# A change to a kernel

A Trainium2 kernel in Tile for eight cores. Each change is traced through the code before it is run; then its result is given, and at the end why.

## The inputs

From the reference program:

~~~python
D_MODEL = 1024
BATCH = 1
SEQ = 512
DEPTH = 2
CHUNK = 64
N_MIXERS = 4
Q_BLOCK = 128
EPS = 1e-6
SUBLN_EPS = 1e-5
NEG = -1e30
N_BUCKETS = 32
MAX_DISTANCE = 128
N_ATT_HEADS = 8
DA_HEADS = N_ATT_HEADS
DA_DIM = D_MODEL // (2 * DA_HEADS)
DA_VDIM = 2 * DA_DIM
CONV_WIDTH = 31
SA_HEADS = N_ATT_HEADS
SA_DIM = D_MODEL // SA_HEADS
SA_LATENT = 256
IDX_HEADS = 8
IDX_DIM = 64
TOPK_MAX = 256
SA_QBLOCK = 64
SA_IN = D_MODEL + SA_LATENT + IDX_HEADS * IDX_DIM + IDX_DIM + IDX_HEADS
SG_CHUNK = 128
SG_WIDTH = 2 * D_MODEL
SG_GROUPS = 8
FFN_DIM = 2816
FFN_CONV = 3
kernel_name = "hybrid_streaming_interleaved_trunk"
~~~

The reference program's inputs, by name, type and shape, before any split over the cores:

~~~text
x: bfloat16 [1, 512, 1024]
c: bfloat16 [1, 1024]
rel_table: bfloat16 [32, 8]
ada_w: bfloat16 [2, 1024, 6144]
ada_b: bfloat16 [2, 6144]
norm_g: bfloat16 [2, 2, 1024]
final_g: bfloat16 [1024]
da_w_in: bfloat16 [1, 1024, 3072]
da_lam: bfloat16 [1, 4, 64]
da_subln_g: bfloat16 [1, 128]
da_w_out: bfloat16 [1, 1024, 1024]
cv_w_pw1: bfloat16 [1, 1024, 2048]
cv_b_pw1: bfloat16 [1, 2048]
cv_w_dw: bfloat16 [1, 31, 1024]
cv_b_dw: bfloat16 [1, 1024]
cv_ln_g: bfloat16 [1, 1024]
cv_ln_b: bfloat16 [1, 1024]
cv_w_pw2: bfloat16 [1, 1024, 1024]
cv_b_pw2: bfloat16 [1, 1024]
sa_w_in: bfloat16 [0, 1024, 1864]
sa_kv_g: bfloat16 [0, 256]
sa_w_uk: bfloat16 [0, 256, 8, 128]
sa_w_uv: bfloat16 [0, 256, 8, 128]
sa_w_out: bfloat16 [0, 1024, 1024]
sg_w_in: bfloat16 [0, 1024, 4096]
sg_b_in: bfloat16 [0, 4096]
sg_ln_g: bfloat16 [0, 2048]
sg_ln_b: bfloat16 [0, 2048]
sg_w_s: bfloat16 [0, 8, 128, 128]
sg_b_s: bfloat16 [0, 8, 128]
sg_w_out: bfloat16 [0, 2048, 1024]
sg_b_out: bfloat16 [0, 1024]
ff_w_up: bfloat16 [2, 1024, 5632]
ff_w_dw: bfloat16 [2, 3, 5632]
ff_b_dw: bfloat16 [2, 5632]
ff_w_down: bfloat16 [2, 2816, 1024]
~~~

## The kernel

This version passes the check below. Parts that the changes do not touch are left out, as marked.

~~~python
import numpy as np
import concourse.bass as bass
from concourse import mybir
BF = mybir.dt.bfloat16
F32 = mybir.dt.float32
I32 = mybir.dt.int32
F16 = mybir.dt.float16
ACTF = mybir.ActivationFunctionType
OP = mybir.AluOpType
AX = mybir.AxisListType
GROUPS = [list(range(8))]
NEG = -1e30
LAM0 = 0.2
MW = (128, 128, 96)
# ... lines 15 to 32 left out
RS = -5.0 / 16.0
def kernel(tc, ins, outs):
# ... lines 35 to 37 left out
    pid = nc.sync.partition_id()
    oh_dram = nc.inline_tensor(_onehot().astype(ml_dtypes.bfloat16), name="bucket_onehot")
    fv_dram = nc.dram_tensor("fv_scratch", [1, 640], BF)
    eng = {mybir.EngineType.PE, mybir.EngineType.Activation, mybir.EngineType.DVE, mybir.EngineType.SP, mybir.EngineType.Pool}
    with tc.sbuf_pool(name="wp", bufs=1) as wp, tc.sbuf_pool(name="work", bufs=2) as sp, \
            tc.psum_pool(name="ps", bufs=5) as pp, tc.psum_pool(name="po", bufs=1) as pop, \
            tc.psum_pool(name="pb", bufs=2) as pbp, tc.manual_schedule(engines=eng):
        def load(dst, src):
            nc.sync.dma_start(out=dst, in_=src)
        def psum():
            return pp.tile([128, 512], F32, name="ps")
        def psumb(dt=BF):
            return pbp.tile([128, 1024], dt, name="pb")
        def bc(ap, n):
            return ap.unsqueeze(2).to_broadcast([ap.shape[0], ap.shape[1], n])
        def bck(ap):
            return ap.unsqueeze(1).to_broadcast([128, 8, ap.shape[1]])
# ... lines 55 to 60 stand in the diff
        load(vrow[V_NG:V_NG + 32], ins["norm_g"][:, :, :].rearrange("l n (k p) -> (l n k) p", p=128))
        tabc = wp.tile([32, 1], BF, name="tabc")
# ... lines 63 to 96 stand in the diff
            small = [(vrow2[V_BD:V_BD + 1], ins["cv_b_dw"][:, :]), (cwr[:], ins["cv_w_dw"][0])]
            for off, nm in ((V_FG, "final_g"), (V_LG, "cv_ln_g"), (V_LB, "cv_ln_b"), (V_PB2, "cv_b_pw2")):
                src = ins[nm][:] if nm == "final_g" else ins[nm][0]
                small.append((vrow2[off:off + 8], src.rearrange("(k p) -> k p", p=128)))
            for i in range(2):
                small.append((vrow2[V_B1 + i:V_B1 + i + 1], ins["cv_b_pw1"][:, bass.ds(pid * 128 + 1024 * i, 128)]))
            for l in range(2):
# ... lines 104 to 119 stand in the diff
            dn = wp.tile([128, 3, 1024], BF, name=f"wdn{l}", tag=("wdn0", "win")[l])
            wup.append(up)
            wdn.append(dn)
            for k in range(0, 8, 2):
                for g in range(2):
                    load(up[:, k:k + 2, g], ins["ff_w_up"][l, 128 * k:128 * k + 256, bass.ds(pid * 352 + 2816 * g, 352)]
                         .rearrange("(k p) c -> p k c", p=128))
            for m in range(3):
                load(dn[:MW[m], m], ins["ff_w_down"][l, 128 * m:128 * m + MW[m]])
        pw1 = wp.tile([128, 8, 2, 128], BF, name="pw1")
        pw2 = wp.tile([128, 8, 1024], BF, name="pw2")
        def load_rest1():
            nc.vector.memset(ada[1][0:1, 0, 0, 0:2], 0.0)
            for jj in range(3):
                for k0 in (0, 4):
# ... lines 135 to 140 stand in the diff
        nc.vector.memset(warm[:], 0.0)
        ident = wp.tile([128, 128], BF, name="ident")
        nc.gpsimd.memset(ident[:], 0.0)
        nc.gpsimd.affine_select(out=ident[:], in_=ident[:], compare_op=OP.not_equal, fill=1.0, base=0,
                                pattern=[[-1, 128]], channel_multiplier=1)
        identh = wp.tile([128, 128], F16, name="identh")
        nc.vector.tensor_copy(identh[:], ident[:])
        anti = wp.tile([128, 128], BF, name="anti")
        nc.gpsimd.memset(anti[:], 0.0)
        nc.gpsimd.affine_select(out=anti[:], in_=anti[:], compare_op=OP.not_equal, fill=1.0, base=-127,
                                pattern=[[1, 128]], channel_multiplier=1)
        ones = wp.tile([128, 128], BF, name="ones")
        nc.vector.memset(ones[:], 1.0 / 1024.0)
        e_hi = float(np.float32(1024e-6).astype(ml_dtypes.bfloat16))
# ... lines 155 to 159 left out
        def warm_pe(n):
            ps = psum()
            for _ in range(n):
                nc.tensor.matmul(ps[:, 0:256], warm[:, 0:128], warm[:], start=True, stop=True)
        pv = psumb()
        nc.tensor.transpose(pv[:, 0:NV1], vrow[:], ident[:NV1, :NV1])
# ... lines 166 to 168 left out
        nc.scalar.activation(cth[:], vT[:, V_C:V_C + 8], ACTF.Tanh, scale=0.5)
# ... lines 170 to 173 left out
        mods = {}
        def allgather(mine, every, pat, stream):
            with tc.collective(replica_groups=GROUPS, shared_outs=[every], sems=1, stream=stream) as cc:
                (r,) = cc.sems
                inc = cc.remote_dma_broadcast_einops(every, mine, remote_sem=r, repeat=pat)
                cc.wait_inc(r, inc, acquire=[every])
        def alltoall(mine, every, pat, stream):
            with tc.collective(replica_groups=GROUPS, shared_outs=[every], sems=1, stream=stream) as cc:
                (r,) = cc.sems
                inc = cc.remote_dma_broadcast_einops(every, mine, remote_sem=r, rearrange=pat)
                cc.wait_inc(r, inc, acquire=[every])
        def ada_part(l, jjs, tag):
            n = len(jjs)
            ps = psum()
            for i, jj in enumerate(jjs):
                for a in range(2):
                    c0 = 2 * i + a
                    for k in range(8):
                        nc.tensor.matmul(ps[:, c0:c0 + 1], ada[l][:, k, jj, 128 * a:128 * a + 128], cact[:, k:k + 1],
                                         start=(k == 0), stop=(k == 7))
            mine = wp.tile([128, n, 2], F32, name=f"am{tag}")
            bias = vT[:, V_AB:V_AB + 12].rearrange("p (a x) -> p x a", a=2)[:, 3 * l + jjs[0]:3 * l + jjs[0] + n]
            nc.vector.tensor_tensor(out=mine[:], in0=ps[:, 0:2 * n].rearrange("p (j c) -> p j c", c=2), in1=bias, op=OP.add)
            ev = wp.tile([128, n, 16], F32, name=f"ae{tag}")
            allgather(mine[:], ev[:].rearrange("p j (r c) -> p j r c", c=2), "R p j c -> S p j R c", "ada")
            for i, jj in enumerate(jjs):
                mods[(l, 2 * jj)] = ev[:, i, 0:8]
                mods[(l, 2 * jj + 1)] = ev[:, i, 8:16]
        def gain(l, which):
            sc = mods[(l, 1 if which == 0 else 4)]
            a = wp.tile([128, 8], F32, name=f"gain{l}{which}")
            o = V_NG + (l * 2 + which) * 8
            nc.vector.scalar_tensor_tensor(out=a[:], in0=sc, scalar=1.0, in1=vT[:, o:o + 8], op0=OP.add, op1=OP.mult)
            return a[:]
        def rsq(ms, n):
            y0 = sp.tile([128, n], F32, name=f"rs_y{n}")
            nc.vector.tensor_scalar(out=y0[:].bitcast(I32), in0=ms.bitcast(I32), scalar1=-0.5, scalar2=1597463007.0,
                                    op0=OP.mult, op1=OP.add)
            t = sp.tile([128, n], F32, name=f"rs_t{n}")
            nc.vector.tensor_tensor(out=t[:], in0=y0[:], in1=y0[:], op=OP.mult)
            nc.vector.tensor_tensor(out=t[:], in0=t[:], in1=ms, op=OP.mult)
            v = sp.tile([128, n], F32, name=f"rs_v{n}")
            nc.vector.scalar_tensor_tensor(out=v[:], in0=t[:], scalar=-4.2, in1=t[:], op0=OP.add, op1=OP.mult)
            nc.vector.scalar_tensor_tensor(out=v[:], in0=v[:], scalar=7.0, in1=t[:], op0=OP.add, op1=OP.mult)
            nc.vector.scalar_tensor_tensor(out=v[:], in0=v[:], scalar=-7.0, in1=y0[:], op0=OP.add, op1=OP.mult)
# ... lines 219 to 226 stand in the diff
            scr = sp.tile([128, 1024], BF, name="xscr", bufs=2)
            nc.scalar.activation(scr[:], xt[:, 2 * h], ACTF.Square, accum_out=ssq[:, 0:1])
            scr2 = sp.tile([128, 1024], BF, name="xscr", bufs=2)
            nc.vector.scalar_tensor_tensor(out=scr2[:], in0=xt[:, 2 * h + 1], scalar=1.0, in1=xt[:, 2 * h + 1],
                                           op0=OP.mult, op1=OP.mult, accum_out=ssq[:, 1:2])
            ms = wp.tile([128, 2], F32, name=f"xms{h}")
            nc.vector.tensor_scalar(out=ms[:], in0=ssq[:], scalar1=1.0 / 1024, scalar2=1e-6, op0=OP.mult, op1=OP.add)
            r = rsq(ms[:], 2)
            dgr = wp.tile([128, 2, 128], F16, name=f"dgr{h}")
            for i in range(2):
                nc.vector.tensor_scalar(out=dgr[:, i], in0=identh[:], scalar1=r[:, i:i + 1], scalar2=None, op0=OP.mult)
            return dgr
        def x_tr(h, dgr):
            pss = []
            for kk in range(4):
                ps = psum()
                for k in range(2):
                    for i in range(2):
                        nc.tensor.matmul(ps[:, 256 * k + 128 * i:256 * k + 128 * i + 128],
                                         xt[:, 2 * h + i, 128 * (2 * kk + k):128 * (2 * kk + k) + 128], dgr[:, i],
                                         start=True, stop=True)
# ... lines 248 to 257 stand in the diff
        qT = wp.tile([128, 512], F16, name="qT")
# ... lines 259 to 275 stand in the diff
        oR = [wp.tile([128, 8, 32], BF, name=f"oR{h}") for h in range(2)]
        att = {}
# ... lines 278 to 295 stand in the diff
            w = 128 * (i + 1)
            es, sm = att[i]
            rs = sp.tile([128, 2], F32, name="rs")
            nc.vector.reciprocal(rs[:], sm[:])
            nc.vector.tensor_tensor(out=rs[:, 1:2], in0=rs[:, 1:2], in1=nlam[:], op=OP.mult)
            p1 = sp.tile([128, 512], F16, name="p1")
            nc.vector.tensor_scalar(out=p1[:, 0:w], in0=es[0][:, 0:w], scalar1=rs[:, 0:1], scalar2=None, op0=OP.mult)
            p = sp.tile([128, 512], F16, name="p")
            nc.vector.scalar_tensor_tensor(out=p[:, 0:w], in0=es[1][:, 0:w], scalar=rs[:, 1:2], in1=p1[:, 0:w],
                                           op0=OP.mult, op1=OP.add)
            att[i] = p
        def tp(i):
            h, ii = i // 2, i % 2
            w = 128 * (i + 1)
            p = att[i]
            if ii == 0:
                opsum[h] = (pop.tile([128, 512], F32, name="po"), sp.tile([128, 2], F32, name="ossq"))
            ops, ossq = opsum[h]
            pb = psumb(F16)
            for kb in range(i + 1):
                nc.tensor.transpose(pb[:, 128 * kb:128 * kb + 128], p[:, 128 * kb:128 * kb + 128], identh[:])
            pT = sp.tile([128, 512], F16, name="pT")
            nc.scalar.copy(pT[:, 0:w], pb[:, 0:w])
            for kb in range(i + 1):
                nc.tensor.matmul(ops[:, 128 * ii:128 * ii + 128], pT[:, 128 * kb:128 * kb + 128], vv[:, kb],
                                 start=(kb == 0), stop=(kb == i))
            scr = sp.tile([128, 128], BF, name="oscr")
            nc.scalar.activation(scr[:], ops[:, 128 * ii:128 * ii + 128], ACTF.Square, accum_out=ossq[:, ii:ii + 1])
        def subln(h):
            ops, ossq = opsum[h]
            ms = sp.tile([128, 2], F32, name="oms")
            nc.vector.tensor_scalar(out=ms[:], in0=ossq[:], scalar1=1.0 / 128, scalar2=1e-5, op0=OP.mult, op1=OP.add)
            r = rsq(ms[:], 2)
            on = sp.tile([128, 2, 128], F16, name="on")
            for ii in range(2):
                nc.vector.tensor_scalar(out=on[:, ii], in0=ops[:, 128 * ii:128 * ii + 128], scalar1=r[:, ii:ii + 1],
                                        scalar2=None, op0=OP.mult)
            att["on"] = on
        def o_send(h):
            on = att["on"]
            pb = psumb(F16)
            for ii in range(2):
                nc.tensor.transpose(pb[:, 128 * ii:128 * ii + 128], on[:, ii], identh[:])
            nc.vector.tensor_scalar(out=oT[h][:], in0=pb[:, 0:256], scalar1=sg8[:, 0:1], scalar2=None, op0=OP.mult)
            alltoall(oT[h][:].rearrange("p (s j) -> p s j", s=8), oR[h][:], "R p S j -> S p R j", f"s{h}")
        def proj_tok(w, rhs, g, h):
            ps = psum()
            for m in range(8):
                for r in range(8):
                    nc.tensor.matmul(ps[:, 32 * m:32 * m + 32], w[:, r, 128 * m:128 * m + 128], rhs[:, r],
                                     start=(r == 0), stop=(r == 7))
            t = sp.tile([128, 8, 32], F32, name="rt")
            nc.vector.tensor_tensor(out=t[:], in0=ps[:, 0:256].rearrange("p (m j) -> p m j", m=8), in1=bc(g, 32), op=OP.mult)
            nc.vector.tensor_tensor(out=xo[h][:], in0=xo[h][:], in1=t[:], op=OP.add)
        nst = {}
        def norm_a(h, a):
            xa = sp.tile([128, 8, 32], F32, name="xa")
            nc.gpsimd.tensor_tensor(out=xa[:], in0=xo[h][:], in1=bc(a, 32), op=OP.mult)
            sq = sp.tile([128, 8, 32], BF, name="sq")
            nc.scalar.activation(sq[:], xo[h][:], ACTF.Square)
            nst[h] = (xa, sq)
        def norm_b(h, s, name, dt=F16):
            xa, sq = nst[h]
            ps = psum()
            nc.tensor.matmul(ps[:, 0:32], ones[:], epsr[:], start=True, stop=False)
            for k in range(8):
                nc.tensor.matmul(ps[:, 0:32], ones[:], sq[:, k], start=False, stop=(k == 7))
            r = rsq(ps[:, 0:32], 32)
            dst = sp.tile([128, 8, 32], dt, name="hm")
            if s is None:
                nc.vector.tensor_tensor(out=dst[:], in0=xa[:], in1=bck(r[:]), op=OP.mult)
            else:
                nc.vector.tensor_tensor(out=xa[:], in0=xa[:], in1=bck(r[:]), op=OP.mult)
                nc.vector.tensor_tensor(out=dst[:], in0=xa[:], in1=bc(s, 32), op=OP.add)
# ... lines 370 to 376 stand in the diff
        def up(h, l, ht, q):
            m, g = q // 2, q % 2
            mw = MW[m]
            if q == 0:
# ... lines 381 to 387 stand in the diff
                                 scale=dT[:mw, q, 3 * l + 2:3 * l + 3])
            nc.vector.scalar_tensor_tensor(out=t[:mw], in0=ps[:mw, 1:257], scalar=dT[:mw, q, 3 * l + 1:3 * l + 2],
                                           in1=t[:mw], op0=OP.mult, op1=OP.add)
            o = sp.tile([128, 256], BF, name=f"cvo{g}")
            nc.vector.scalar_tensor_tensor(out=o[:mw], in0=ps[:mw, 0:256], scalar=dT[:mw, q, 3 * l:3 * l + 1],
                                           in1=t[:mw], op0=OP.mult, op1=OP.add)
            cvs[(h, q)] = o
        def silu(h, m):
            mw = MW[m]
            sg = sp.tile([128, 256], BF, name="sg")
            nc.scalar.activation(sg[:mw], cvs[(h, 2 * m)][:mw], ACTF.Silu)
            cvs[("sg", h)] = sg
        def hmul(h, m):
            mw = MW[m]
            nc.vector.tensor_tensor(out=cvs[("hid", h)][:mw, m], in0=cvs[("sg", h)][:mw], in1=cvs[(h, 2 * m + 1)][:mw], op=OP.mult)
        def down(h, l, g, part):
            hid = cvs[("hid", h)]
            if part == 0:
                cvs[("dn", h)] = [psum() for _ in range(4)]
                for m in range(8):
                    for kt in range(2):
                        nc.tensor.matmul(cvs[("dn", h)][m // 2][:, 256 * (m % 2):256 * (m % 2) + 256],
# ... lines 410 to 430 stand in the diff
            ps = psum()
            for r in range(8):
# ... lines 433 to 448 stand in the diff
            for k in range(8):
                nc.tensor.matmul(pa[:, 0:256], pw1[:, k, 0], ht[:, k, o:o + 256], start=(k == 0), stop=(k == 7))
            t = sp.tile([128, 256], F32, name="glt", tag="cvt0")
            nc.scalar.activation(t[:], pg[:, 0:256], ACTF.Tanh, bias=bgh[:, 0:1], scale=0.5)
            av = sp.tile([128, 256], F32, name="gla", tag="cvt1")
            nc.vector.tensor_scalar(out=av[:], in0=pa[:, 0:256], scalar1=vT2[:, V_B1:V_B1 + 1], scalar2=None, op0=OP.add)
            nc.vector.scalar_tensor_tensor(out=gb[:, 30 + 256 * h:286 + 256 * h], in0=t[:], scalar=1.0, in1=av[:], op0=OP.add, op1=OP.mult)
        def conv(h, t0, t1):
            if t0 == 0:
                cvs[("pc", h)] = pop.tile([128, 512], F32, name="po")
            pc = cvs[("pc", h)]
            for tap in range(t0, t1):
                nc.tensor.matmul(pc[:, 0:256], dg[:, tap], gb[:, 256 * h + tap:256 * h + tap + 256], start=(tap == 0), stop=(tap == 30))
# ... lines 462 to 464 left out
            nc.vector.tensor_scalar(out=cb[:], in0=pc[:, 0:256], scalar1=vT2[:, V_BD:V_BD + 1], scalar2=None, op0=OP.add)
            alltoall(cb[:].rearrange("p (s j) -> p s j", s=8), cR[h][:], "R p S j -> S p R j", f"s{h}")
        def ln(h):
            sq = sp.tile([128, 8, 32], BF, name="sq")
            nc.scalar.activation(sq[:], cR[h][:], ACTF.Square)
            ps = psum()
            for k in range(8):
                nc.tensor.matmul(ps[:, 0:32], ones[:], cR[h][:, k], start=(k == 0), stop=(k == 7))
            for k in range(8):
                nc.tensor.matmul(ps[:, 32:64], ones[:], sq[:, k], start=(k == 0), stop=(k == 7))
            mu = sp.tile([128, 32], F32, name="mu")
            nc.vector.tensor_copy(mu[:], ps[:, 0:32])
            xc = sp.tile([128, 8, 32], F32, name="xc")
            nc.vector.tensor_tensor(out=xc[:], in0=cR[h][:], in1=bck(mu[:]), op=OP.subtract)
            xg = sp.tile([128, 8, 32], F32, name="xa")
            nc.gpsimd.tensor_tensor(out=xg[:], in0=xc[:], in1=bc(vT2[:, V_LG:V_LG + 8], 32), op=OP.mult)
            va = sp.tile([128, 32], F32, name="va")
            nc.vector.tensor_tensor(out=va[:], in0=mu[:], in1=mu[:], op=OP.mult)
            nc.vector.tensor_tensor(out=va[:], in0=ps[:, 32:64], in1=va[:], op=OP.subtract)
            nc.vector.tensor_scalar(out=va[:], in0=va[:], scalar1=0.0, scalar2=1e-6, op0=OP.max, op1=OP.add)
            r = rsq(va[:], 32)
            nc.vector.tensor_tensor(out=xg[:], in0=xg[:], in1=bck(r[:]), op=OP.mult)
            nc.vector.tensor_tensor(out=xg[:], in0=xg[:], in1=bc(vT2[:, V_LB:V_LB + 8], 32), op=OP.add)
            si = sp.tile([128, 8, 32], BF, name="si")
            nc.scalar.activation(si[:], xg[:], ACTF.Silu)
            nc.vector.tensor_tensor(out=xo[h][:], in0=xo[h][:], in1=bc(pbg[:], 32), op=OP.add)
            cvs[("si", h)] = si
        def finish(h):
            hf = norm_b(h, None, "f", BF)
            pb = psumb()
            for k in range(8):
                nc.tensor.transpose(pb[:32, 128 * k:128 * k + 128], hf[:, k], ident[:])
            fo = wp.tile([32, 1024], BF, name=f"fo{h}")
            nc.vector.tensor_copy(fo[:, 0:512], pb[:32, 0:512])
            nc.scalar.copy(fo[:, 512:1024], pb[:32, 512:1024])
            fr = wp.tile([32, 8, 1024], BF, name=f"fr{h}", tag=("pw2", "ada0")[h])
            allgather(fo[:], fr[:], "R p f -> S p R f", f"s{h}")
            nc.sync.dma_start(out=out[0, 256 * h:256 * h + 256, :].rearrange("(r j) c -> j r c", r=8), in_=fr[:])
        ht0 = new_ht("0")
        fps, fps2 = psum(), psum()
        nc.tensor.matmul(fps[0:1, 0:320], tabc[:], oh[:, 0:320], start=True, stop=True)
        nc.tensor.matmul(fps2[0:1, 0:320], tabc[:], oh[:, 320:640], start=True, stop=True)
        fvr = wp.tile([1, 640], BF, name="fvr")
# ... lines 508 to 522 stand in the diff
        ls = wp.tile([128, 2], F32, name="ls")
        nc.vector.tensor_reduce(out=ls[:], in_=lp[:], axis=AX.X, op=OP.add)
        le = wp.tile([128, 2], F32, name="le")
# ... lines 526 to 581 stand in the diff
        nc.vector.tensor_scalar(out=cw[:], in0=pc[:, 0:31], scalar1=0.5, scalar2=None, op0=OP.mult)
        nc.vector.memset(gb[:, 0:30], 0.0)
        dg = wp.tile([128, 31, 128], BF, name="dg", tag="xt")
        for t0 in range(0, 31, 4):
# ... lines 586 to 631 stand in the diff
        conv(1, 0, 16)
        proj_tok(pw2, cvs[("si", 0)], g1b, 0)
        norm_a(0, b2)
        conv(1, 16, 31)
# ... lines 636 to 672 stand in the diff
~~~

## The check

Each version is built for the chip and then run in the instruction-level simulator with its race detector on. The run must end, and the outputs must be finite and agree with the reference within bounds. A version can fail by a data race, a semaphore race, a deadlock, NaN or inf, wrong values, a read of memory that it has not written, or a refusal by the build. The simulator fills memory that was never written with NaN and refuses most reads of bytes that still belong to an earlier tile. Tile gives a tile its slot at its first write; tiles of one tag take their slots in the order in which the code first writes them, while other ready work may be reordered; a deadlock over slots is found when the kernel is built.

## Change 1, to the kernel above

~~~diff
--- before.py
+++ after.py
@@ -55,6 +55,18 @@
         V_C, V_AB, V_NG, NV1 = 0, 8, 20, 52
         vrow = wp.tile([NV1, 128], BF, name="vrow")
         load(vrow[V_C:V_C + 8], ins["c"][0].rearrange("(k p) -> k p", p=128))
+        xt = wp.tile([128, 4, 1024], BF, name="xt")
+        def load_x(i):
+            load(xt[:, i], ins["x"][0, 128 * i:128 * i + 128])
+        load_x(0)
+        load_x(1)
+        ada = [wp.tile([128, 8, 3, 256], BF, name=f"ada{l}") for l in range(2)]
+        def load_ada(l, jj, k0):
+            load(ada[l][:, k0:k0 + 4, jj, :],
+                 ins["ada_w"][l, 128 * k0:128 * k0 + 512, bass.ds(pid * 256 + 2048 * jj, 256)]
+                 .rearrange("(k p) c -> p k c", p=128))
+        for k0 in (0, 4):
+            load_ada(0, 0, k0)
         for a in range(2):
             load(vrow[V_AB + 6 * a:V_AB + 6 * a + 6],
                  ins["ada_b"][:, :].rearrange("l (j q) -> (l j) q", j=3)[:, bass.ds(pid * 256 + 128 * a, 128)])
@@ -63,34 +75,22 @@
         load(tabc[:], ins["rel_table"][:, :])
         oh = wp.tile([32, 640], BF, name="oh")
         load(oh[:], oh_dram[:, :])
-        ada = [wp.tile([128, 8, 3, 256], BF, name=f"ada{l}") for l in range(2)]
-        def load_ada(l, jj, k0):
-            load(ada[l][:, k0:k0 + 4, jj, :],
-                 ins["ada_w"][l, 128 * k0:128 * k0 + 512, bass.ds(pid * 256 + 2048 * jj, 256)]
-                 .rearrange("(k p) c -> p k c", p=128))
-        for k0 in (0, 4):
-            load_ada(0, 0, k0)
-        xt = wp.tile([128, 4, 1024], BF, name="xt")
-        for i in range(2):
-            load(xt[:, i], ins["x"][0, 128 * i:128 * i + 128])
-        win = wp.tile([128, 8, 3, 128], BF, name="win")
-        for j in range(3):
+        win = wp.tile([128, 3, 8, 128], BF, name="win")
+        def load_win(j):
             for k0 in (0, 4):
-                load(win[:, k0:k0 + 4, j, :],
+                load(win[:, j, k0:k0 + 4, :],
                      ins["da_w_in"][0, 128 * k0:128 * k0 + 512, bass.ds(pid * 128 + 1024 * j, 128)]
                      .rearrange("(k p) c -> p k c", p=128))
-        for i in range(2, 4):
-            load(xt[:, i], ins["x"][0, 128 * i:128 * i + 128])
-        V_FG, V_LG, V_LB, V_PB2, V_BD, V_B1, V_SG, NV2 = 0, 8, 16, 24, 32, 33, 35, 36
+        load_win(0)
+        V_FG, V_LG, V_LB, V_PB2, V_BD, V_B1, NV2 = 0, 8, 16, 24, 32, 33, 35
         vrow2 = wp.tile([NV2, 128], BF, name="vrow2")
+        sgrow = wp.tile([1, 128], BF, name="sgrow")
         lamr = wp.tile([128, 4, 64], BF, name="lamr")
         xo_row = wp.tile([64, 1024], BF, name="xo_row")
         drow = wp.tile([8, 2, 352], BF, name="drow")
         cwr = wp.tile([31, 128], BF, name="cwr")
         bm = wp.tile([128, 512], BF, name="bm")
         wout = wp.tile([128, 8, 1024], BF, name="wout")
-        load(lamr[:], ins["da_lam"][0].partition_broadcast(128))
-        load(vrow2[V_SG:V_SG + 1], ins["da_subln_g"][:, :])
         def load_bm():
             load(bm[:], bass.AP(fv_dram, 0, [[1, 128], [1, 512]]))
         def load_rest0():
@@ -104,16 +104,16 @@
                 for g in range(2):
                     small.append((drow[3 * l:3 * l + 3, g], ins["ff_w_dw"][l, :, bass.ds(pid * 352 + 2816 * g, 352)]))
                     small.append((drow[6 + l:7 + l, g], ins["ff_b_dw"][l:l + 1, bass.ds(pid * 352 + 2816 * g, 352)]))
+            for jj in (1, 2):
+                for k0 in (0, 4):
+                    load_ada(0, jj, k0)
             for h in range(2):
                 load(xo_row[32 * h:32 * h + 32], ins["x"][0, bass.ds(pid * 32 + 256 * h, 32), :])
             for r in range(8):
                 load(wout[:, r], ins["da_w_out"][0, 128 * r:128 * r + 128])
-                for _ in range(2):
-                    load(*small.pop(0))
-            for jj in (1, 2):
-                for k0 in (0, 4):
-                    load_ada(0, jj, k0)
             load_ff(0)
+            for a in small:
+                load(*a)
         wup, wdn = [], []
         def load_ff(l):
             up = wp.tile([128, 8, 2, 352], BF, name=f"wup{l}", tag=("wup0", "wout")[l])
@@ -135,6 +135,8 @@
                     load_ada(1, jj, k0)
             for g in range(2):
                 load(pw1[:, :, g], ins["cv_w_pw1"][0, :, bass.ds(pid * 128 + 1024 * g, 128)].rearrange("(k p) c -> p k c", p=128))
+        def load_pw2():
+            nc.vector.memset(pw2[0:1, 0, 0:2], 0.0)
             for r in range(8):
                 load(pw2[:, r], ins["cv_w_pw2"][0, 128 * r:128 * r + 128])
         warm = wp.tile([128, 256], BF, name="warm")
@@ -219,8 +221,8 @@
             return v
         xo = [wp.tile([128, 8, 32], F32, name=f"xo{h}") for h in range(2)]
         def new_ht(nm):
-            t = wp.tile([128, 8, 514], F16, name=f"ht{nm}", tag="ht", bufs=2)
-            nc.gpsimd.memset(t[:, :, 0:2], 0.0)
+            t = [wp.tile([128, 8, 258], F16, name=f"ht{nm}{h}", tag=f"ht{h}", bufs=2) for h in range(2)]
+            nc.gpsimd.memset(t[0][:, :, 0:2], 0.0)
             return t
         def x_sq(h):
             ssq = wp.tile([128, 2], F32, name=f"xssq{h}")
@@ -248,10 +250,10 @@
                 pss.append(ps)
             return pss
         def x_ev(h, pss, ht, a1, s1):
-            for K in range(8):
+            for K in (0, 1, 2, 3, 4, 5, 6, 7):
                 src = pss[K // 2][:, 256 * (K % 2):256 * (K % 2) + 256]
-                dst = ht[:, K, 2 + 256 * h:258 + 256 * h]
-                if K % 2 == 0:
+                dst = ht[h][:, K, 2:258]
+                if K // 2 % 2 == 0:
                     nc.vector.tensor_scalar(out=dst, in0=src, scalar1=a1[:, K:K + 1], scalar2=s1[:, K:K + 1], op0=OP.mult, op1=OP.add)
                 else:
                     nc.scalar.activation(dst, src, ACTF.Identity, bias=s1[:, K:K + 1], scale=a1[:, K:K + 1])
@@ -259,17 +261,17 @@
         kT = wp.tile([128, 512], F16, name="kT")
         vv = wp.tile([128, 4, 128], BF, name="vv")
         def qkv(h, ht):
-            o = 2 + 256 * h
+            ht, o = ht[h], 2
             pq, pk, pvv = psum(), psum(), psum()
             for k in range(8):
-                nc.tensor.matmul(pq[:, 0:256], win[:, k, 0], ht[:, k, o:o + 256], start=(k == 0), stop=(k == 7))
+                nc.tensor.matmul(pq[:, 0:256], win[:, 0, k], ht[:, k, o:o + 256], start=(k == 0), stop=(k == 7))
             nc.vector.tensor_scalar(out=qT[:, 256 * h:256 * h + 256], in0=pq[:, 0:256], scalar1=0.125, scalar2=None, op0=OP.mult)
             for k in range(8):
-                nc.tensor.matmul(pk[:, 0:256], win[:, k, 1], ht[:, k, o:o + 256], start=(k == 0), stop=(k == 7))
+                nc.tensor.matmul(pk[:, 0:256], win[:, 1, k], ht[:, k, o:o + 256], start=(k == 0), stop=(k == 7))
             nc.scalar.copy(kT[:, 256 * h:256 * h + 256], pk[:, 0:256])
             for i in range(2):
                 for k in range(8):
-                    nc.tensor.matmul(pvv[:, 128 * i:128 * i + 128], ht[:, k, o + 128 * i:o + 128 * i + 128], win[:, k, 2],
+                    nc.tensor.matmul(pvv[:, 128 * i:128 * i + 128], ht[:, k, o + 128 * i:o + 128 * i + 128], win[:, 2, k],
                                      start=(k == 0), stop=(k == 7))
             nc.scalar.copy(vv[:, 2 * h:2 * h + 2].rearrange("p a b -> p (a b)"), pvv[:, 0:256])
         oT = [wp.tile([128, 256], BF, name=f"oT{h}") for h in range(2)]
@@ -278,18 +280,25 @@
         opsum = {}
         def lg(i):
             w = 128 * (i + 1)
-            ps = [psum(), psum()]
+            if i < 2:
+                t = psum()
+                ps = [t[:, 0:w], t[:, 256:256 + w]]
+            else:
+                ps = [psum()[:, 0:w], psum()[:, 0:w]]
             for m in range(2):
-                nc.tensor.matmul(ps[m][:, 0:w], anti[:], bm[:, 384 - 128 * i:512], start=True, stop=False)
-                nc.tensor.matmul(ps[m][:, 0:w], qT[64 * m:64 * m + 64, 128 * i:128 * i + 128], kT[64 * m:64 * m + 64, 0:w],
+                nc.tensor.matmul(ps[m], anti[:], bm[:, 384 - 128 * i:512], start=True, stop=False)
+                nc.tensor.matmul(ps[m], qT[64 * m:64 * m + 64, 128 * i:128 * i + 128], kT[64 * m:64 * m + 64, 0:w],
                                  start=False, stop=True)
             sm = sp.tile([128, 2], F32, name="sm")
             nm = sp.tile([128, 2], F32, name="nm")
+            if i < 2:
+                nc.vector.tensor_reduce(out=nm[:], in_=t[:].rearrange("p (m w) -> p m w", m=2)[:, :, 0:w], axis=AX.X, op=OP.max, negate=True)
             es = []
             for m in range(2):
-                nc.vector.tensor_reduce(out=nm[:, m:m + 1], in_=ps[m][:, 0:w], axis=AX.X, op=OP.max, negate=True)
+                if i >= 2:
+                    nc.vector.tensor_reduce(out=nm[:, m:m + 1], in_=ps[m], axis=AX.X, op=OP.max, negate=True)
                 e = sp.tile([128, 512], F16, name=f"e{m}")
-                nc.scalar.activation(e[:, 0:w], ps[m][:, 0:w], ACTF.Exp, bias=nm[:, m:m + 1], accum_out=sm[:, m:m + 1])
+                nc.scalar.activation(e[:, 0:w], ps[m], ACTF.Exp, bias=nm[:, m:m + 1], accum_out=sm[:, m:m + 1])
                 es.append(e)
             att[i] = (es, sm)
         def sm2(i):
@@ -370,7 +379,9 @@
             return dst
         def gather(h, s, ht, name):
             hm = norm_b(h, s, name)
-            allgather(hm[:], ht[:, :, 2 + 256 * h:258 + 256 * h].rearrange("p k (r j) -> p k r j", r=8),
+            if h == 1 and name != "B":
+                nc.gpsimd.tensor_copy(ht[1][:, :, 0:2], ht[0][:, :, 256:258])
+            allgather(hm[:], ht[h][:, :, 2:258].rearrange("p k (r j) -> p k r j", r=8),
                       "R p k j -> S p k R j", f"s{h}")
         dT = wp.tile([128, 6, 8], F32, name="dT")
         cvs = {}
@@ -381,7 +392,7 @@
                 cvs[("hid", h)] = wp.tile([128, 3, 256], BF, name=f"hid{h}")
             ps = psum()
             for k in range(8):
-                nc.tensor.matmul(ps[:mw, 0:258], wup[l][:, k, g, 128 * m:128 * m + mw], ht[:, k, 256 * h:256 * h + 258],
+                nc.tensor.matmul(ps[:mw, 0:258], wup[l][:, k, g, 128 * m:128 * m + mw], ht[h][:, k, :],
                                  start=(k == 0), stop=(k == 7))
             t = sp.tile([128, 256], F32, name=f"cvt{g}")
             nc.scalar.activation(t[:mw], ps[:mw, 2:258], ACTF.Identity, bias=dT[:mw, q, 6 + l:7 + l],
@@ -410,21 +421,21 @@
                                          wdn[l][:MW[kt], kt, 128 * m:128 * m + 128], hid[:MW[kt], kt],
                                          start=(kt == 0 and m % 2 == 0), stop=False)
                 return
-            pd = wp.tile([128, 8, 8, 32], BF, name=f"pd{h}")
+            pd = wp.tile([128, 8, 256], BF, name=f"pd{h}")
             for m in range(8):
                 ps = cvs[("dn", h)][m // 2][:, 256 * (m % 2):256 * (m % 2) + 256]
                 if m % 2 == 0:
                     for b in range(2):
                         nc.tensor.matmul(cvs[("dn", h)][m // 2][:, 256 * b:256 * b + 256], wdn[l][:MW[2], 2, 128 * (m + b):128 * (m + b) + 128],
                                          hid[:MW[2], 2], start=False, stop=(b == 1))
-                dst = pd[:, :, m, :]
-                src = ps.rearrange("p (s j) -> p s j", s=8)
-                if m % 2 == 0:
+                dst = pd[:, m, :]
+                src = ps
+                if m // 2 % 2 == 0:
                     nc.vector.tensor_scalar(out=dst, in0=src, scalar1=g[:, m:m + 1], scalar2=None, op0=OP.mult)
                 else:
                     nc.scalar.activation(dst, src, ACTF.Copy, scale=g[:, m:m + 1])
             rv = wp.tile([128, 8, 256], BF, name=f"rv{l}{h}", tag=f"rv{h}")
-            alltoall(pd[:].rearrange("p s m j -> p s (m j)"), rv[:], "R p S f -> S p R f", f"s{h}")
+            alltoall(pd[:].rearrange("p m (s j) -> p m s j", s=8), rv[:].rearrange("p r (m j) -> p r m j", m=8), "R p m S j -> S p R m j", f"s{h}")
             cvs[("rv", h)] = rv
         def sum_rv(h, a):
             rv = cvs[("rv", h)]
@@ -433,16 +444,20 @@
                 nc.tensor.matmul(ps[:, 0:256], ident[:], rv[:, r], start=(r == 0), stop=(r == 7))
             nc.vector.tensor_tensor(out=xo[h][:], in0=ps[:, 0:256].rearrange("p (m j) -> p m j", m=8), in1=xo[h][:], op=OP.add)
             norm_a(h, a)
-        def up_all(h, l, ht):
-            for m in range(3):
+        def ups(h, l, ht, ms, flush=True):
+            for m in ms:
                 up(h, l, ht, 2 * m)
+                if ("pend", h) in cvs:
+                    hmul(h, cvs.pop(("pend", h)))
+                up(h, l, ht, 2 * m + 1)
                 silu(h, m)
-                up(h, l, ht, 2 * m + 1)
-                hmul(h, m)
+                cvs[("pend", h)] = m
+            if flush:
+                hmul(h, cvs.pop(("pend", h)))
         gb = wp.tile([128, 542], BF, name="gb")
         cR = [wp.tile([128, 8, 32], BF, name=f"cR{h}") for h in range(2)]
         def conf_up(h, ht):
-            o = 2 + 256 * h
+            ht, o = ht[h], 2
             pa, pg = psum(), psum()
             for k in range(8):
                 nc.tensor.matmul(pg[:, 0:256], pw1[:, k, 1], ht[:, k, o:o + 256], start=(k == 0), stop=(k == 7))
@@ -508,15 +523,21 @@
         nc.scalar.copy(fvr[:, 0:320], fps[0:1, 0:320])
         nc.scalar.copy(fvr[:, 320:640], fps2[0:1, 0:320])
         nc.scalar.dma_start(out=fv_dram[:, :], in_=fvr[:])
+        dgr0 = x_sq(0)
+        ada_part(0, [0], "00")
+        nc.vector.memset(win[0:1, 1, 0, 0:2], 0.0)
+        load_win(1)
         load_bm()
+        load_win(2)
+        load(lamr[:], ins["da_lam"][0].partition_broadcast(128))
+        load(sgrow[:], ins["da_subln_g"][:, :])
+        load_x(2)
+        load_x(3)
         load_rest0()
-        ada_part(0, [0], "00")
-        dgr0 = x_sq(0)
         pss = x_tr(0, dgr0)
         a1 = gain(0, 0)
         s1 = mods[(0, 0)]
         x_ev(0, pss, ht0, a1, s1)
-        dgr1 = x_sq(1)
         qkv(0, ht0)
         lp = wp.tile([128, 2, 64], F32, name="lp")
         nc.vector.tensor_tensor(out=lp[:], in0=lamr[:, 0:4:2, :], in1=lamr[:, 1:4:2, :], op=OP.mult)
@@ -526,56 +547,68 @@
         nc.scalar.activation(le[:], ls[:], ACTF.Exp)
         nlam = wp.tile([128, 1], F32, name="nlam")
         nc.vector.scalar_tensor_tensor(out=nlam[:], in0=le[:, 1:2], scalar=-LAM0, in1=le[:, 0:1], op0=OP.add, op1=OP.subtract)
+        psg = psumb()
+        nc.tensor.transpose(psg[:, 0:1], sgrow[:], ident[:1, :1])
+        sg8 = wp.tile([128, 1], F32, name="sg8")
+        nc.vector.tensor_scalar(out=sg8[:], in0=psg[:, 0:1], scalar1=(1.0 - LAM0) * RS, scalar2=None, op0=OP.mult)
         nc.vector.memset(bm[64:128, 448:512], NEG)
-        pss = x_tr(1, dgr1)
-        x_ev(1, pss, ht0, a1, s1)
         lg(0)
         lg(1)
         sm2(0)
-        qkv(1, ht0)
         tp(0)
         sm2(1)
+        tp(1)
+        subln(0)
+        dgr1 = x_sq(1)
+        o_send(0)
+        pss = x_tr(1, dgr1)
+        x_ev(1, pss, ht0, a1, s1)
+        ada_part(0, [1, 2], "01")
+        qkv(1, ht0)
         lg(2)
-        tp(1)
+        lg(3)
+        sm2(2)
+        pb = psumb()
+        for k in range(8):
+            nc.tensor.transpose(pb[:, 64 * k:64 * k + 64], xo_row[:, 128 * k:128 * k + 128], ident[:64, :64])
+        for h in range(2):
+            nc.scalar.copy(xo[h][:], pb[:, 0:512].rearrange("p (k a j) -> p a k j", k=8, a=2)[:, h])
+        tp(2)
+        g1 = mods[(0, 2)]
+        a2 = gain(0, 1)
+        proj_tok(wout, oR[0], g1, 0)
+        norm_a(0, a2)
+        sm2(3)
+        tp(3)
+        htA = new_ht("A")
+        gather(0, mods[(0, 3)], htA, "A")
+        subln(1)
+        o_send(1)
         pv2 = psumb()
         nc.tensor.transpose(pv2[:, 0:NV2], vrow2[:], ident[:NV2, :NV2])
         vT2 = wp.tile([128, NV2], F32, name="vT2")
         nc.vector.tensor_scalar(out=vT2[:, 0:16], in0=pv2[:, 0:16], scalar1=RS, scalar2=None, op0=OP.mult)
         nc.vector.tensor_copy(vT2[:, 16:NV2], pv2[:, 16:NV2])
-        sg8 = wp.tile([128, 1], F32, name="sg8")
-        nc.vector.tensor_scalar(out=sg8[:], in0=vT2[:, V_SG:V_SG + 1], scalar1=(1.0 - LAM0) * RS, scalar2=None, op0=OP.mult)
         bgh = wp.tile([128, 1], F32, name="bgh")
         nc.vector.tensor_scalar(out=bgh[:], in0=vT2[:, V_B1 + 1:V_B1 + 2], scalar1=0.5, scalar2=None, op0=OP.mult)
-        subln(0)
-        lg(3)
-        o_send(0)
-        sm2(2)
-        tp(2)
-        ada_part(0, [1, 2], "01")
-        sm2(3)
-        tp(3)
-        subln(1)
-        pb = psumb()
-        for k in range(8):
-            nc.tensor.transpose(pb[:, 64 * k:64 * k + 64], xo_row[:, 128 * k:128 * k + 128], ident[:64, :64])
-        for h in range(2):
-            nc.scalar.copy(xo[h][:], pb[:, 0:512].rearrange("p (k a j) -> p a k j", k=8, a=2)[:, h])
-        o_send(1)
-        g1 = mods[(0, 2)]
-        a2 = gain(0, 1)
-        proj_tok(wout, oR[0], g1, 0)
-        norm_a(0, a2)
         pb = psumb()
         for m in range(3):
             for g in range(2):
                 nc.tensor.transpose(pb[:MW[m], 8 * (2 * m + g):8 * (2 * m + g) + 8], drow[:, g, 128 * m:128 * m + MW[m]], ident[:8, :8])
-        htA = new_ht("A")
-        gather(0, mods[(0, 3)], htA, "A")
         nc.vector.tensor_copy(dT[:, 0:4], pb[:, 0:32].rearrange("p (a b) -> p a b", b=8))
         nc.vector.tensor_copy(dT[:96, 4:6], pb[:96, 32:48].rearrange("p (a b) -> p a b", b=8))
+        tsil = sp.tile([128, 2], F32, name="tsil")
+        nc.scalar.activation(tsil[:], warm[:, 0:2], ACTF.Silu)
+        ups(0, 0, htA, [0], flush=False)
         proj_tok(wout, oR[1], g1, 1)
         norm_a(1, a2)
+        up(0, 0, htA, 2)
+        hmul(0, cvs.pop(("pend", 0)))
         gather(1, mods[(0, 3)], htA, "A")
+        up(0, 0, htA, 3)
+        silu(0, 1)
+        cvs[("pend", 0)] = 1
+        load_rest1()
         pc = psumb()
         nc.tensor.transpose(pc[:, 0:31], cwr[:], ident[:31, :31])
         cw = wp.tile([128, 31], BF, name="cw")
@@ -586,46 +619,37 @@
             t1 = min(31, t0 + 4)
             nc.gpsimd.tensor_tensor(out=dg[:, t0:t1], in0=ident[:].unsqueeze(1).to_broadcast([128, t1 - t0, 128]),
                                     in1=bc(cw[:, t0:t1], 128), op=OP.mult)
-        def ffn(l, ht, g, a, nxt, s_nxt, mid=None):
-            up_all(0, l, ht)
-            down(0, l, g, 0)
-            down(0, l, g, 1)
-            for m in range(2):
-                up(1, l, ht, 2 * m)
-                silu(1, m)
-                up(1, l, ht, 2 * m + 1)
-                hmul(1, m)
-                if m == 0 and mid:
-                    mid()
-            sum_rv(0, a())
+        ups(0, 0, htA, [2])
+        g2a = mods[(0, 5)]
+        down(0, 0, g2a, 0)
+        down(0, 0, g2a, 1)
+        ups(1, 0, htA, [0], flush=False)
+        ada_part(1, [0, 1, 2], "1")
+        load_pw2()
+        ups(1, 0, htA, [1], flush=False)
+        b1 = gain(1, 0)
+        b2 = gain(1, 1)
+        g1b = mods[(1, 2)]
+        pbg = wp.tile([128, 8], F32, name="pbg")
+        nc.vector.tensor_tensor(out=pbg[:], in0=g1b, in1=vT2[:, V_PB2:V_PB2 + 8], op=OP.mult)
+        htB = new_ht("B")
+        def ffn_tail(l, ht, a, g, after):
             up(1, l, ht, 4)
+            hmul(1, cvs.pop(("pend", 1)))
+            sum_rv(0, a)
+            up(1, l, ht, 5)
             silu(1, 2)
-            if nxt is not None:
-                gather(0, s_nxt(), nxt, "n")
-            else:
-                finish(0)
-            up(1, l, ht, 5)
+            after()
             hmul(1, 2)
             down(1, l, g, 0)
             down(1, l, g, 1)
-        late = {}
-        def mid0():
-            ada_part(1, [0, 1, 2], "1")
-            late["b1"] = gain(1, 0)
-            late["b2"] = gain(1, 1)
-            t = wp.tile([128, 8], F32, name="pbg")
-            nc.vector.tensor_tensor(out=t[:], in0=mods[(1, 2)], in1=vT2[:, V_PB2:V_PB2 + 8], op=OP.mult)
-            late["pbg"] = t
-        load_rest1()
-        htB = new_ht("B")
-        ffn(0, htA, mods[(0, 5)], lambda: late["b1"], htB, lambda: mods[(1, 0)], mid0)
-        b1, b2, pbg = late["b1"], late["b2"], late["pbg"]
-        g1b = mods[(1, 2)]
+        ffn_tail(0, htA, b1, g2a, lambda: gather(0, mods[(1, 0)], htB, "B"))
         conf_up(0, htB)
         sum_rv(1, b1)
         conv(0, 0, 8)
         gather(1, mods[(1, 0)], htB, "B")
         conv(0, 8, 31)
+        nc.vector.memset(wout[0:1, 0, 0:2], 0.0)
         load_ff(1)
         conf_up(1, htB)
         ln(0)
@@ -636,37 +660,21 @@
         htC = new_ht("C")
         gather(0, mods[(1, 3)], htC, "C")
         ln(1)
-        up(0, 1, htC, 0)
-        silu(0, 0)
-        up(0, 1, htC, 1)
-        hmul(0, 0)
+        ups(0, 1, htC, [0], flush=False)
         proj_tok(pw2, cvs[("si", 1)], g1b, 1)
         norm_a(1, b2)
         up(0, 1, htC, 2)
-        silu(0, 1)
+        hmul(0, cvs.pop(("pend", 0)))
         gather(1, mods[(1, 3)], htC, "C")
         up(0, 1, htC, 3)
-        hmul(0, 1)
-        up(0, 1, htC, 4)
-        silu(0, 2)
-        up(0, 1, htC, 5)
-        hmul(0, 2)
+        silu(0, 1)
+        cvs[("pend", 0)] = 1
+        ups(0, 1, htC, [2])
         fg = vT2[:, V_FG:V_FG + 8]
         g2b = mods[(1, 5)]
         down(0, 1, g2b, 0)
         down(0, 1, g2b, 1)
-        for m in range(2):
-            up(1, 1, htC, 2 * m)
-            silu(1, m)
-            up(1, 1, htC, 2 * m + 1)
-            hmul(1, m)
-        sum_rv(0, fg)
-        up(1, 1, htC, 4)
-        silu(1, 2)
-        up(1, 1, htC, 5)
-        hmul(1, 2)
-        finish(0)
-        down(1, 1, g2b, 0)
-        down(1, 1, g2b, 1)
+        ups(1, 1, htC, [0, 1], flush=False)
+        ffn_tail(1, htC, fg, g2b, lambda: finish(0))
         sum_rv(1, fg)
         finish(1)
~~~

### Trace

1. Hunks in order.
- Loads: `xt`, `ada[0]` move up. `win` becomes `[128, 3, 8, 128]`, loaded per j. `V_SG` goes (NV2 36 to 35) and `sgrow` [1,128] is new.
- `load_rest0`: `small` is drained at the end. `load_pw2` is split out, with a memset of `pw2`.
- `new_ht`: two [128,8,258] tiles, tags `ht0`/`ht1`, bufs 2.
- `x_ev`, `qkv`: new indices; engine chosen by `K // 2 % 2`.
- `lg`: for i<2 one PSUM bank holds both maps, with one reduce.
- `gather`: a Pool copy of two halo columns.
- `up`, `down`: per-half `ht`; `pd` is [128,8,256] with a new exchange pattern.
- `ups` replaces `up_all`, with a `("pend", h)` key.
- Main sequence: reordered; `psg`, `tsil`, memsets of `win` and `wout`, and `ffn_tail` are new.

2. Early loads. Does each read follow its load? `x_sq(0)` reads `xt[:, 0]` and `xt[:, 1]`, loaded by `load_x(0)`, `load_x(1)`. `x_sq(1)` and `x_tr(1)` come after `load_x(2)`, `load_x(3)`. `dg` (tag `xt`, 7936 of 8192 bytes) is first written after `x_tr(1)`. `lamr` is loaded before `lp`. `ada[0]` jj 1 and 2 are loaded in `load_rest0`, before `ada_part(0, [1, 2], "01")`.

3. `nc.vector.memset(win[0:1, 1, 0, 0:2], 0.0)` holds back `load_win(1)`, which overwrites those bytes. Could SP stop for ever behind it? DVE reaches it after `x_sq(0)` and the add in `ada_part`, which need `xt[0:2]`, `vrow` and `ada[0]` jj 0, all issued earlier on SP. No cycle. `load_bm` still follows the scalar-queue write of `fv_dram`. `win[:, 2, k]` and the two others match `win[:, j, k0:k0 + 4, :]`. `wdn1` in tag `win` is 6144 bytes, the same as `win`.

4. `small` holds 2+4+2+8 = 16 entries; the old loop popped 8 × 2 = 16, and the new one loads all. `vrow2` rows: 0–31 from four vectors, 32 `cv_b_dw`, 33–34 `cv_b_pw1`; 35 rows, all written before the `pv2` transpose. `sg8` now comes from `psg`: in [1,128], identity `ident[:1, :1]`, out [128,1] BF. The Trainium skill (PSUM) says a 2-byte transpose writes pairs and zeroes the half-word after an odd count. That touches `psg` column 1 and `pv2` column 35, which nobody reads. `sg8` is written before `o_send(0)`; `vT2` is written before `bgh`, `pbg`, `conf_up` and `ln`.

5. Split `ht`. Are the halo columns written? For h=0, `memset(t[0][:, :, 0:2], 0.0)`. For h=1, names A and C: `tensor_copy(ht[1][:, :, 0:2], ht[0][:, :, 256:258])`. Half 0 fills columns 2..257, so 256 and 257 are its last two tokens, matching the old columns 256 and 257. `ht0` and `htB` lack the half-1 halo, but `qkv` and `conf_up` use `o = 2`. `up` reads `ht[h][:, k, :]`, 258 wide, all written. The copy is SBUF to SBUF on Pool, legal, and its bytes are disjoint from the gather's 2:258. It needs `gather(0, ...)` complete, which every core issues earlier, so no cross-core cycle.

6. Slots of `ht1`: `ht0` takes slot 0, A slot 1, B slot 0 after `qkv(1)`, C slot 1 after `up(1, 0, htA, 5)`. All those reads precede in code. Tag `ht0` goes likewise: C's memset comes after the last read of `htA[0]`. Growth is 16512 − 16448 = 64 bytes plus about 300 for `sgrow` and `tsil`; the total cannot be formed.

7. `lg` for i=0: `t[:, 0:128]`, `t[:, 256:384]`; for i=1: 0:256, 256:512, exactly one bank. The m=1 bias matmul has `start=True`, which clears bits over the whole bank. Is m=0 harmed? Its group ended with `stop=True` before, and the skill says only bits are cleared, not data. The reduce reads [128,2,w] into `nm` [128,2], both maps written. ACT Exp waits on `nm`, so DVE and ACT do not meet on the bank there. The m loop finishes on PE before the reduce.

8. Row tiles: the qk matmuls use partitions 0–63 (m=0) and 64–127 (m=1) and now write one bank. The skill warns that different row tiles may not access a bank at the same time. Can they run together? Order is anti, qk0, anti, qk1, and the second `anti[:]` spans all 128 rows. It shares row groups with qk0 and with qk1, and the skill has matmuls starting and completing in program order. So qk0 and qk1 are separated by a full-array matmul. This closes on hardware reasoning; a cruder detector could still object, so some doubt remains.

9. `psum()[:, 0:w]` keeps no tile variable. `gain` returns `a[:]` the same way and it is read much later, so an AP alone keeps the tile usable.

10. Buffers in the new order. Tag `ps` has 5: x_tr 4, qkv 3, lg(2)+lg(3) 4, down 4; each set is drained by ops written right after it. Tag `po` has 1: opened by tp(0), last read in subln(0), reopened by tp(2), last read in subln(1), then conv(0). `pb` tiles are each drained immediately. `e0/e1`: lg(0), lg(1) occupy both slots; sm2(0), sm2(1) read them before lg(2), lg(3). `on` is replaced only after `o_send(0)`.

11. `ups`, h=0, layer 0: [0] gives pend 0; `up(…, 2)`; `hmul(0, pop)`; `up(…, 3)`; silu 1; pend 1. Then `ups(0, 0, htA, [2])`: up 4, hmul 1, up 5, silu 2, hmul 2. `("sg", h)` is overwritten only after the pending hmul. For h=1: [0], [1], then `ffn_tail` does up 4, hmul 1, up 5, silu 2, hmul 2. So hid m=0,1,2 are each written once before `down`, and `pend` is empty when q==0 makes the next `hid`. cvo1 never has over two live: m's is read by hmul before m+1's is written.

12. `down`: `pd[:, m, :]` is token-ordered; `p m (s j) -> p m s j` with `R p m S j -> S p R m j` sends 32 tokens of each m to core S, landing in `rv[:, r]` as (m j). `sum_rv` reads it as `p (m j)`. Segments are 128 × 8 of 64 bytes per peer, the same shape as the gather's scattered writes. Evacuation by `m // 2 % 2` gives each bank one reader, and each bank's last matmul precedes its first read.

13. Late part. `memset(wout[0:1, 0, 0:2])` comes after both `proj_tok(wout, ...)`; `wup1` takes tag `wout` after it. `load_pw2` memsets then loads `pw2`, read later by `proj_tok(pw2, ...)`; `fr0` reuses its tag after both. `ffn_tail(l, ht, a, g, after)` is called with `b1, g2a` and `fg, g2b`, in that order. `pbg` is a tile, and `pbg[:]` in `ln` fits. `g1` and `a2` follow `ada_part(0, [1, 2])`. `tsil` reads `warm`, already memset.

14. Weighing. No unordered access, unwritten read, slot cycle or wrong index remains. The riskiest new accesses are the shared logits bank, closed by the full-row `anti` matmul between the two qk matmuls, and the halo copy, closed by `ht[0][:, :, 256:258]` being the last two gathered tokens. The forecast is a pass, with residual doubt about the row-tile treatment and the unseen space total.

Verdict before the run: it passes the check (chance of passing: 77 in 100).

### Result

The version failed with a data race.

~~~text
concourse.bass_interp.WorkerRaceCondition: Worker process crashed during simulation: 1 (exit code 1), 2 (exit code 1), 3 (exit code 1), 4 (exit code 1), 5 (exit code 1), 6 (exit code 1), 7 (exit code 1), 8 (exit code 1)
Worker 1 raised bass_rust.PsumBankConflict: PSUM bank conflict (core 0): PE WRITE(ps_374) and the earlier PE WRITE(ps_374) both use PSUM bank 4, partitions 0-31, and nothing orders them: the earlier instruction is PE instruction #140 and engine PE is only synchronized with PE instructions through #136. PSUM collision: two Tensor Engine matmuls from different row tiles (stationary operands at SBUF partitions 0 and 64, tiling mode 64x128) write the same PSUM bank quadrant (partitions 0-127 and 0-127) without ordering. The PE array runs different row tiles of one tiling mode concurrently; on trn2 [cut]
Prior Instruction I-376 :  PE Matmult out=[dt.float32@ps_374_set:[[512, 128], [1, 128]]] in=[dt.float16@kT_175_set:[[512, 64], [1, 128]], dt.float16@qT_174_set:[[512, 64], [1, 128]]] start_tensor_calc=False stop_tensor_calc=True tile_size=(64, 128) tile_position=(0, 0) ldweights=False  layer=timed_kernel
Current Instruction I-378 :  PE Matmult out=[dt.float32@ps_374_set+256:[[512, 128], [1, 128]]] in=[dt.float16@kT_175_set+32768:[[512, 64], [1, 128]], dt.float16@qT_174_set+32768:[[512, 64], [1, 128]]] start_tensor_calc=False stop_tensor_calc=True tile_size=(64, 128) tile_position=(64, 0) ldweights=False  update:S[PE_88]+=4 layer=timed_kernel
Prior Instruction Traceback:
File "kernel.py", line 555, in kernel
lg(0)
File "kernel.py", line 290, in lg
nc.tensor.matmul(ps[m], qT[64 * m:64 * m + 64, 128 * i:128 * i + 128], kT[64 * m:64 * m + 64, 0:w],
~~~

## Trying a fix

The message names two PE writes of `ps_374` in bank 4: I-376, the m=0 product with `tile_position=(0, 0)`, and I-378, the m=1 product at offset 256 with `tile_position=(64, 0)`. `qT[64 * m:64 * m + 64, ...]` gives them different 64-row tiles. Step 8 raised this but trusted the `anti` matmul between them. That gives only queue order: I-376 is PE instruction #140, and PE is synchronized only through #136. The change set this off in `lg(0)` by `t = psum()` and the two slices of `t`; `lg(1)` repeats it. The message is cut after "on trn2". A repair must give each row tile its own bank, as i>=2 already does. The shared reduce then has to be split too, since it reads both maps from `t`. No other printed bank mixes row tiles of one tiling mode.

~~~diff
--- before.py
+++ after.py
@@ -281,9 +281,6 @@
         def lg(i):
             w = 128 * (i + 1)
-            if i < 2:
-                t = psum()
-                ps = [t[:, 0:w], t[:, 256:256 + w]]
-            else:
-                ps = [psum()[:, 0:w], psum()[:, 0:w]]
+            ts = [psum(), psum()]
+            ps = [t[:, 0:w] for t in ts]
             for m in range(2):
                 nc.tensor.matmul(ps[m], anti[:], bm[:, 384 - 128 * i:512], start=True, stop=False)
@@ -292,10 +289,7 @@
             sm = sp.tile([128, 2], F32, name="sm")
             nm = sp.tile([128, 2], F32, name="nm")
-            if i < 2:
-                nc.vector.tensor_reduce(out=nm[:], in_=t[:].rearrange("p (m w) -> p m w", m=2)[:, :, 0:w], axis=AX.X, op=OP.max, negate=True)
             es = []
             for m in range(2):
-                if i >= 2:
-                    nc.vector.tensor_reduce(out=nm[:, m:m + 1], in_=ps[m], axis=AX.X, op=OP.max, negate=True)
+                nc.vector.tensor_reduce(out=nm[:, m:m + 1], in_=ps[m], axis=AX.X, op=OP.max, negate=True)
                 e = sp.tile([128, 512], F16, name=f"e{m}")
                 nc.scalar.activation(e[:, 0:w], ps[m], ACTF.Exp, bias=nm[:, m:m + 1], accum_out=sm[:, m:m + 1])
~~~

Two live PSUM tiles never share a bank, so the m=0 and m=1 products can no longer meet. `lg(0)` and `lg(1)` together take four of the five `ps` buffers, and each tile is drained by its own Exp, so no slot cycle arises; the SBUF total is unchanged. The run stopped at `lg(0)`, so the halo copy, the new `pd` exchange and the later reordering remain untested. They trace clean, which leaves moderate doubt. Chance of passing: 82 in 100.

The patched version passed the check.

The run confirms that with each map in its own bank the race is gone and the rest of the change passes in the simulator; it was not run on a chip. The patch cures the fault by removing the shared bank, with no added wait. Separate banks were not the only possible repair, as the fix text says they must be: the rule also allows a real synchronization between the two products, which was not tried. It gives up the packed bank and the single reduce for i<2, a small part of the change. The reduce edits follow from the split; no run tested them alone.

## Why change 1 failed

The deciding rule is on the Trainium skill's PSUM page: different row tiles may not access one bank at the same time, and software must synchronize them. Before the change, `ps = [psum(), psum()]` kept the two score matmuls in separate banks, which is what protected these lines.

For the chip, the skill measures error 1004 or wrong sums when row tiles collide. Whether the intervening 128-row matmul keeps these two apart on silicon was not tried.

The trace in hindsight. Step 8 found the exact pair and then dismissed it: "qk0 and qk1 are separated by a full-array matmul". It took row groups shared with `anti`, and completion in program order, for ordering. The warning it cited asks for software synchronization, and no semaphore or dependence on another engine stands between the two in `lg`. That the change removed the separate banks should have decided the forecast. Step 14's "No unordered access" was therefore false: it offered the `anti` matmul as the closing line.

Step 7 looked at the column ranges, the accumulation bits, DVE against ACT and PE against the reduce, all sound here, but not at PE against PE.

Step 14 also named the halo copy among the riskiest accesses. That copy is unchanged in the patched version, which passes.

To carry over. When a change packs outputs of matmuls of one tiling mode whose stationary operands start at different SBUF partitions (here 0 and 64) into one PSUM bank quadrant, require a real synchronization between them or separate banks; a full-array matmul in between on the same queue is not accepted as ordering.
